# A change to a kernel

A Trainium2 kernel in Tile. Each change is traced through the code before it is run; then its result is given, and at the end why.

## The inputs

From the reference program:

~~~python
D_MODEL = 1024
BATCH = 1
SEQ = 512
DEPTH = 1
N_HEADS = 8
HEAD_DIM = 64
N_KV = 2
GQA = N_HEADS // N_KV
CMP_BLOCK = 32
CMP_STRIDE = 16
SLC_BLOCK = 64
N_SLC = 16
WINDOW = 512
Q_BLOCK = 128
SLC_Q_BLOCK = 64
FORCE_SCORE = 1e4
SCALE = 1.0 / math.sqrt(HEAD_DIM)
CONV_WIDTH = D_MODEL
CONV_K = 3
D_FF = 4 * D_MODEL
EPS = 1e-6
NEG_INF = -1e30
QW = N_HEADS * HEAD_DIM
KVW = N_KV * HEAD_DIM
SPLITS = (QW, KVW, KVW, KVW, KVW, KVW, KVW, 3 * N_HEADS,
          CONV_WIDTH, CONV_WIDTH, CONV_WIDTH, D_MODEL, D_MODEL)
PROJ_WIDTH = sum(SPLITS)
SPLIT_POINTS = tuple(int(v) for v in np.cumsum(SPLITS)[:-1])
kernel_name = "hybrid_nsa_shortconv_gated_block"
_drawn_inputs = setup_inputs
def setup_inputs(seed: int = 0) -> dict:
    key = jax.random.key(seed)
    ks = jax.random.split(key, 16)
    nrm = jax.random.normal
    L = DEPTH
    return {
        "x": nrm(ks[0], (BATCH, SEQ, D_MODEL), jnp.float32),
        "norm1_g": 1.0 + 0.1 * nrm(ks[1], (L, D_MODEL), jnp.float32),
        "w_in": nrm(ks[2], (L, D_MODEL, PROJ_WIDTH), jnp.float32) * D_MODEL ** -0.5,
        "q_norm_g": 1.0 + 0.1 * nrm(ks[3], (L, HEAD_DIM), jnp.float32),
        "k_norm_g": 1.0 + 0.1 * nrm(ks[4], (L, 3, HEAD_DIM), jnp.float32),
        "cmp_pos_k": 0.1 * nrm(ks[5], (L, CMP_BLOCK, HEAD_DIM), jnp.float32),
        "cmp_pos_v": 0.1 * nrm(ks[6], (L, CMP_BLOCK, HEAD_DIM), jnp.float32),
        "w_cmp_k": nrm(ks[7], (L, CMP_BLOCK * HEAD_DIM, HEAD_DIM), jnp.float32) * (CMP_BLOCK * HEAD_DIM) ** -0.5,
        "w_cmp_v": nrm(ks[8], (L, CMP_BLOCK * HEAD_DIM, HEAD_DIM), jnp.float32) * (CMP_BLOCK * HEAD_DIM) ** -0.5,
        "conv_w": nrm(ks[9], (L, CONV_K, CONV_WIDTH), jnp.float32) * CONV_K ** -0.5,
        "w_branch_a": nrm(ks[10], (L, QW, D_MODEL), jnp.float32) * QW ** -0.5,
        "w_branch_b": nrm(ks[11], (L, CONV_WIDTH, D_MODEL), jnp.float32) * CONV_WIDTH ** -0.5,
        "w_out": nrm(ks[12], (L, D_MODEL, D_MODEL), jnp.float32) * D_MODEL ** -0.5,
        "norm2_g": 1.0 + 0.1 * nrm(ks[13], (L, D_MODEL), jnp.float32),
        "w_up": nrm(ks[14], (L, D_MODEL, D_FF), jnp.float32) * D_MODEL ** -0.5,
        "w_down": nrm(ks[15], (L, D_FF, D_MODEL), jnp.float32) * D_FF ** -0.5,
    }
def setup_inputs(seed=0):
    import zlib
    import numpy as np
    out = dict(_drawn_inputs(seed))
    spreads = {}
    factors = {'q_norm_g': 3.747, 'k_norm_g': 4.887, 'cmp_pos_k': 8.0}
    for name, (base, spread) in spreads.items():
        noise = np.random.default_rng([zlib.crc32(name.encode()), seed]).standard_normal(out[name].shape)
        drawn = base * np.exp(spread * noise) if base else spread * noise
        out[name] = __import__('jax').numpy.asarray(drawn.astype(out[name].dtype))
    for name, factor in factors.items():
        out[name] = (out[name] * factor).astype(out[name].dtype)
    return out
~~~

## The kernel

This version passes the check below. Parts that the changes do not touch are left out, as marked.

~~~python
from contextlib import ExitStack
import concourse.bass as bass
import concourse.tile as tile
from concourse import mybir
F32 = mybir.dt.float32
F32R = mybir.dt.float32r
AF = mybir.ActivationFunctionType
ALU = mybir.AluOpType
AX = mybir.AxisListType
PSUM = bass.MemoryType.PSUM
P = 128
S = 512
DM = 1024
NH = 8
HD = 64
NT = S // P
NKO = DM // P
# ... lines 18 to 24 stand in the diff
C_QS, C_SL, C_ID, C_DD, C_DC, C_MK = 60, 68, 76, 204, 716, 844
C_ALL = 972
class Weights:
    def __init__(self, nc, raw, hl, flat, sizes):
        self.nc, self.raw, self.hl, self.flat = nc, raw, hl, flat
        self.sizes = sizes
        self.offs = [0]
        for n in sizes:
            self.offs.append(self.offs[-1] + P * n)
# ... lines 34 to 39 stand in the diff
            k, n = self.nl, self.sizes[self.nl]
            t = self.raw.tile([P, WMAX], F32, name="w_raw", tag="w_raw")
            src = self.flat[self.offs[k] : self.offs[k] + P * n].rearrange("(p n) -> p n", p=P)
# ... lines 43 to 61 stand in the diff
def layer(tc, flat, sizes, x, cst, wck, wcv, g1, g2, out):
    nc = tc.nc
    top = ExitStack()
    def pool(name, bufs=1, psum=False, side=None):
        kw = dict(name=name, bufs=bufs, reuse_waits="tile")
        if psum:
            kw["space"] = PSUM
        if side:
            kw["side"] = side
        es = ExitStack()
        p = es.enter_context(tc.tile_pool(**kw))
        return p, es.close
    top.enter_context(tc.manual_schedule())
    cp, close_cp = pool("cp")
    wraw, close_wraw = pool("wraw", 3)
    whl, close_whl = pool("whl", 4)
    xtp, close_xtp = pool("xtp")
# ... lines 79 to 103 stand in the diff
    xh = xtp.tile([P, NKO, S], F32R, name="xh")
    xl = xtp.tile([P, NKO, S], F32R, name="xl")
    def rms_scale(dst, ss, n):
        nc.vector.tensor_scalar(dst, ss, 1.0 / n, EPS, op0=ALU.mult, op1=ALU.add)
# ... lines 108 to 118 stand in the diff
            for k in range(4):
                ko = 4 * kk + k
                nc.tensor.transpose(pt[:, k, :], src[:, ko * P : (ko + 1) * P], ident)
            h = hi[:, 4 * kk : 4 * kk + 4, c * P : (c + 1) * P]
            nc.scalar.activation(h, pt, AF.Copy)
            nc.vector.tensor_tensor(
                lo[:, 4 * kk : 4 * kk + 4, c * P : (c + 1) * P], pt, h.bitcast(F32), ALU.subtract
            )
    def mm3(ps, a, b, start, stop):
        nc.tensor.matmul(ps, a[0], b[0], start=start, stop=False)
        nc.tensor.matmul(ps, a[0], b[1], start=False, stop=False)
        nc.tensor.matmul(ps, a[1], b[0], start=False, stop=stop)
    q_sb = pre.tile([P, NT, 512], F32, name="q_sb")
    q_ss = cp.tile([P, NT, NH], F32, name="q_ss")
    sq = pre.tile([P, 512], F32, name="sq")
# ... lines 134 to 143 stand in the diff
    for c in range(NT):
        ps = ps_acc.tile([P, 512], F32, name="acc", tag="acc")
        for kp in range(4):
            hi, lo = W.get(kp)
            for k in range(2):
# ... lines 149 to 155 stand in the diff
        nc.vector.tensor_reduce(
            q_ss[:, c, :], sq.rearrange("p (h d) -> p h d", d=HD), AX.X, ALU.add
        )
# ... lines 159 to 165 stand in the diff
    zp, close_zp = pool("zp", side="right")
# ... lines 167 to 179 stand in the diff
    V = qkv.tile([P, NT, 4, 2, HD], F32R, name="V")
    KS1 = [qkv.tile([P, S], F32R, name=f"KS1_{i}") for i in range(4)]
    KS2 = [qkv.tile([P, S], F32R, name=f"KS2_{i}") for i in range(4)]
    QS = [qkv.tile([P, S], F32R, name=f"QS_{h}") for h in range(NH)]
    gq8 = cp.tile([P, NH], F32, name="gq8")
# ... lines 185 to 217 stand in the diff
            nc.tensor.transpose(pt[:, c, :], q_sb[:, c, hp * P : (hp + 1) * P], ident)
        flat_pt = pt.rearrange("p c t -> p (c t)")
        for e in range(2):
            h = 2 * hp + e
            a, b = slice(e * HD, (e + 1) * HD), slice((1 - e) * HD, (2 - e) * HD)
            sc = gq8[a, h : h + 1]
            nc.scalar.activation(QS[h][a, :], flat_pt[a, :], AF.Copy, scale=sc)
            nc.vector.scalar_tensor_tensor(
                QS[h][b, :], flat_pt[a, :], sc, QS[h][a, :].bitcast(F32),
                op0=ALU.mult, op1=ALU.subtract,
            )
    def k_item(i):
        pt = ps_tr.tile([P, 4, P], F32, name="ptr", tag="tr")
        for c in range(NT):
            nc.tensor.transpose(
                pt[:, c, :], kn[:, c, i, :, :].rearrange("p a d -> p (a d)"), ident
            )
        flat_pt = pt.rearrange("p c t -> p (c t)")
        sc = cs[:, C_GK + 1 + i // 2 : C_GK + 2 + i // 2]
        nc.scalar.activation(KS1[i], flat_pt, AF.Copy, scale=sc)
# ... lines 238 to 324 stand in the diff
            vcn[:, 1, :], ps[:64, :HD], vcn[:, 0, :].bitcast(F32), ALU.subtract
        )
        for g in range(2):
            for r in range(4):
                dst = VC[32 * r : 32 * r + 32, g, :, :]
                src = vcn[32 * g : 32 * g + 32, :, :].bitcast(F32)
                if r % 2:
                    nc.vector.tensor_copy(dst, src)
                else:
                    nc.scalar.activation(dst, src, AF.Copy)
    def cmp_kt():
# ... lines 336 to 508 stand in the diff
        nc.gpsimd.memset(u[:, 0:2], 0.0)
# ... lines 510 to 531 stand in the diff
    oh = bp.tile([P, 4, S], F32R, name="oh")
    ol = bp.tile([P, 4, S], F32R, name="ol")
    mp, close_mp = pool("mp", side="right")
    mh = mp.tile([P, NKO, S], F32R, name="mh")
    ml = mp.tile([P, NKO, S], F32R, name="ml")
    gp, close_gp = pool("gp", 2)
    def split(hi, lo, src):
        nc.scalar.activation(hi, src, AF.Copy)
        nc.vector.tensor_tensor(lo, src, hi.bitcast(F32), ALU.subtract)
# ... lines 541 to 547 stand in the diff
            ci += 1
            if n == 0 and i == 0:
                for k in range(4):
                    split(oh[:, k, :], ol[:, k, :], oT[:, k, :])
# ... lines 552 to 565 stand in the diff
    hl = hp_.tile([P, NKO, S], F32R, name="hl")
    x1 = [hp_.tile([P, DM], F32, name=f"x1_{c}") for c in range(NT)]
    np_, close_np = pool("np")
    g2b = np_.tile([P, DM], F32, name="g2b")
    junk2 = np_.tile([P, 512], F32, name="junk2")
    hn = [np_.tile([P, DM], F32, name=f"hn{b}") for b in range(2)]
    st2 = cp.tile([P, NT, 2], F32, name="st2")
# ... lines 573 to 580 stand in the diff
    def res_add(c, nh, ps):
        v = x1[c][:, nh * 512 : (nh + 1) * 512]
        nc.vector.tensor_tensor(v, ps, v, ALU.add)
        return v
    def tok_gemm(ci, act, koff, after, tok_outer):
        if not tok_outer:
            acc = [ps_acc.tile([P, 512], F32, name="acc", tag="acc") for _ in range(NT)]
            for kp in range(4):
                hi, lo = W.get(ci + kp)
# ... lines 590 to 600 left out
                ps = ps_acc.tile([P, 512], F32, name="acc", tag="acc")
# ... lines 602 to 613 left out
        nc.scalar.activation(junk2, v, AF.Square, accum_out=st2[:, c, 0:1])
    def o_second(c, ps):
        v = res_add(c, 1, ps)
        nc.scalar.activation(junk2, v, AF.Square, accum_out=st2[:, c, 1:2])
# ... lines 618 to 628 left out
    up, close_up = pool("up", 2)
    rp, close_rp = pool("rp", 2)
    def new_act():
        return (
            up.tile([P, NKO, S], F32R, name="uh", tag="uh"),
            up.tile([P, NKO, S], F32R, name="ul", tag="ul"),
        )
    def act_evac(ps, act, f):
        r = rp.tile([P, S], F32, name="r", tag="r")
        nc.scalar.activation(r, ps, AF.Relu)
        nc.vector.scalar_tensor_tensor(r, ps, 0.0, r, op0=ALU.max, op1=ALU.mult)
# ... lines 640 to 656 stand in the diff
            res_add(c, nh, ps)
        return f
    def out_evac(nh):
        def f(c, ps):
            v = res_add(c, nh, ps)
            nc.sync.dma_start(out[c * P : (c + 1) * P, nh * 512 : (nh + 1) * 512], v)
        return f
    for g in range(4):
        nxt = None
        if g < 3:
            nxt = new_act()
            up_group(ci, nxt)
            ci += 8
        for nh in range(2):
            last = g == 3
# ... lines 672 to 678 stand in the diff
    import numpy as np
    out = []
    def add(m):
        k, n = m.shape
        out.append(np.ascontiguousarray(m.reshape(k // P, P, n).transpose(1, 0, 2)).reshape(P, -1))
    def cols(w, c0, n=P):
# ... lines 685 to 696 stand in the diff
    for n in range(NKO):
        add(cols(w_in, GA0 + n * P))
        add(cols(w_in, GB0 + n * P))
        add(cols(w_a, n * P))
        add(cols(w_b, n * P))
    for nh in range(2):
        for kp in range(4):
            add(w_out[256 * kp : 256 * kp + 256, 512 * nh : 512 * nh + 512])
# ... lines 705 to 717 left out
    sizes = [a.shape[1] for a in out]
# ... lines 719 to 724 left out
    sl = np.broadcast_to(2.0 ** -(h + 1.0), (P, NH)).astype(f)
# ... lines 726 to 728 left out
    dd = np.where(dist >= 0, -dist, NEG).astype(f)
# ... lines 730 to 733 left out
    dc = np.where(ok, -dist, NEG).astype(f).reshape(P, -1)
    mk = ok.astype(f).reshape(P, -1)
    return qs, sl, np.eye(P, dtype=f), dd, dc, mk
# ... lines 737 to 741 left out
    flat, sizes = _chunks(
        a["w_in"][0], a["w_branch_a"][0], a["w_branch_b"][0], a["w_out"][0], a["w_up"][0], a["w_down"][0]
    )
# ... lines 745 to 750 left out
    cw = a["conv_w"][0].reshape(3, NKO, P).transpose(2, 1, 0).reshape(P, 24)
    cst = np.concatenate(
        [pos(a["cmp_pos_k"][0]), pos(a["cmp_pos_v"][0]), gq, gk, cw, *_constants()], axis=1
    )
# ... lines 755 to 771 left out
~~~

## The check

Each version is built for the chip and then run in the instruction-level simulator with its race detector on. The run must end, and the outputs must be finite and agree with the reference within bounds. A version can fail by a data race, a semaphore race, a deadlock, NaN or inf, wrong values, a read of memory that it has not written, or a refusal by the build. The simulator fills memory that was never written with NaN and refuses most reads of bytes that still belong to an earlier tile. Tile gives a tile its slot at its first write; tiles of one tag take their slots in the order in which the code first writes them, while other ready work may be reordered; a deadlock over slots is found when the kernel is built. The race detector takes semaphore waits and drains, with what follows from them, as order. Queue order serves between TensorE's matmuls and transposes, except in the row-tile case below; on another engine it does not order a compute instruction's write after an earlier compute instruction's read, whatever the distance. It also counts as data races, when nothing orders them, two engines on one PSUM bank and 32-partition quadrant, reads included; two matmuls from different row tiles of one tiling mode into one bank and quadrant; and two Pool instructions in which different Q7 cores both read or both write the same 16 partitions, the cores being counted from each operand's start partition. A wait on an engine's compute instruction covers its earlier compute instructions. Most reads of SBUF or PSUM bytes last written under another tensor's name are refused, padding included.

## Change 1, to the kernel above

~~~diff
--- before.py
+++ after.py
@@ -18,7 +18,7 @@
 NFF = 4 * DM // P
 EPS = 1e-6
 NEG = -1.0e30
-WMAX = 1072
+WMAX = 1024
 Q0, KC0, VC0, KS0, VS0, KW0, VW0, G0 = 0, 512, 640, 768, 896, 1024, 1152, 1280
 CB0, CC0, CX0, GA0, GB0 = 1304, 2328, 3352, 4376, 5400
 C_POSK, C_POSV, C_GQ, C_GK, C_CW = 0, 16, 32, 33, 36
@@ -34,6 +34,7 @@
         self.loaded = {}
         self.parts = {}
         self.nl = 0
+        self.step = 0
         self.ns = 0
     def load_to(self, i):
         while self.nl <= min(i, len(self.sizes) - 1):
@@ -43,19 +44,31 @@
             self.nc.sync.dma_start(t[:, :n], src)
             self.loaded[k] = t
             self.nl += 1
-    def split_to(self, i):
-        nc = self.nc
-        while self.ns <= min(i, len(self.sizes) - 1):
-            k, n = self.ns, self.sizes[self.ns]
+    def split_step(self):
+        nc, k = self.nc, self.ns
+        if k >= len(self.sizes):
+            return
+        n = self.sizes[k]
+        if self.step == 0:
             self.load_to(k)
-            t = self.loaded.pop(k)
             hi = self.hl.tile([P, WMAX], F32R, name="w_hi", tag="w_hi")
             lo = self.hl.tile([P, WMAX], F32R, name="w_lo", tag="w_lo")
-            nc.scalar.activation(hi[:, :n], t[:, :n], AF.Copy)
-            nc.vector.tensor_tensor(lo[:, :n], t[:, :n], hi[:, :n].bitcast(F32), ALU.subtract)
             self.parts[k] = (hi, lo)
+        hi, lo = self.parts[k]
+        t = self.loaded[k]
+        v = slice(0, n // 2) if self.step < 2 else slice(n // 2, n)
+        if self.step % 2 == 0:
+            nc.scalar.activation(hi[:, v], t[:, v], AF.Copy)
+        else:
+            nc.vector.tensor_tensor(lo[:, v], t[:, v], hi[:, v].bitcast(F32), ALU.subtract)
+        self.step = (self.step + 1) % 4
+        if self.step == 0:
+            self.loaded.pop(k)
             self.ns += 1
             self.load_to(self.ns + 2)
+    def split_to(self, i):
+        while self.ns <= min(i, len(self.sizes) - 1):
+            self.split_step()
     def get(self, i):
         self.split_to(i)
         return self.parts[i]
@@ -79,25 +92,27 @@
     qkv, close_qkv = pool("qkv")
     sp, close_sp = pool("sp", side="right")
     pre, close_pre = pool("pre")
-    ps_tr, close_ps_tr = pool("ps_tr0", 4, psum=True, side="right")
-    ps_acc, close_ps_acc = pool("ps_acc0", 4, psum=True, side="right")
+    ps_t, close_ps_t = pool("ps_t", 2, psum=True, side="left")
+    ps_tr, close_ps_tr = pool("ps_tr", 2, psum=True, side="left")
+    ps_acc, close_ps_acc = pool("ps_acc0", 4, psum=True, side="left")
     W = Weights(nc, wraw, whl, flat, sizes)
     xs = [sp.tile([P, DM], F32, name=f"x{c}") for c in range(NT)]
     g1b = sp.tile([P, DM], F32, name="g1b")
     cs = cp.tile([P, C_ALL], F32, name="cs")
-    nc.sync.dma_start(xs[0], x[0:P, :])
-    nc.scalar.dma_start(g1b, g1.partition_broadcast(P))
-    nc.scalar.dma_start(cs, cst)
-    W.load_to(0)
-    nc.sync.dma_start(xs[1], x[P : 2 * P, :])
+    warm = cp.tile([P, 1], F32, name="warm")
+    nc.vector.memset(warm, 1.0)
+    nc.scalar.activation(warm, warm, AF.Sqrt)
+    def load_x(c):
+        nc.sync.dma_start(xs[c], x[c * P : (c + 1) * P, :])
+    for b in range(2):
+        nc.sync.dma_start(xs[0][:, b * 512 : b * 512 + 512], x[0:P, b * 512 : b * 512 + 512])
+    nc.sync.dma_start(g1b, g1.partition_broadcast(P))
+    nc.scalar.dma_start(cs[:, C_ID : C_ID + P], cst[:, C_ID : C_ID + P])
     W.load_to(1)
-    nc.sync.dma_start(xs[2], x[2 * P : 3 * P, :])
-    nc.sync.dma_start(xs[3], x[3 * P : 4 * P, :])
+    load_x(1)
     W.load_to(2)
     wck_t = pre.tile([P, 16, HD], F32, name="wck_t")
     wcv_t = pre.tile([P, 16, HD], F32, name="wcv_t")
-    nc.scalar.dma_start(wck_t, wck.rearrange("p (l e) -> p l e", e=HD))
-    nc.scalar.dma_start(wcv_t, wcv.rearrange("p (l e) -> p l e", e=HD))
     ident = cs[:, C_ID : C_ID + P]
     junk = sp.tile([P, DM], F32, name="junk")
     st1 = cp.tile([P, NT], F32, name="st1")
@@ -108,11 +123,22 @@
         nc.scalar.activation(dst, dst, AF.Sqrt)
         nc.vector.reciprocal(dst, dst)
     def norm_chunk(c):
-        nc.scalar.activation(junk, xs[c], AF.Square, accum_out=st1[:, c : c + 1])
-        rms_scale(st1[:, c : c + 1], st1[:, c : c + 1], DM)
-        nc.vector.scalar_tensor_tensor(
-            xs[c], xs[c], st1[:, c : c + 1], g1b, op0=ALU.mult, op1=ALU.mult
-        )
+        ss = st1[:, c : c + 1]
+        if c == 0:
+            nc.scalar.activation(junk[:, :512], xs[c][:, :512], AF.Square, accum_out=ss)
+            nc.vector.tensor_tensor_reduce(
+                junk[:, 512:], xs[c][:, 512:], xs[c][:, 512:], 1.0, 0.0,
+                op0=ALU.mult, op1=ALU.add, accum_out=warm,
+            )
+            nc.vector.tensor_tensor(ss, ss, warm, ALU.add)
+        else:
+            nc.scalar.activation(junk, xs[c], AF.Square, accum_out=ss)
+        rms_scale(ss, ss, DM)
+        for b in range(2):
+            v = slice(b * 512, b * 512 + 512)
+            nc.vector.scalar_tensor_tensor(
+                xs[c][:, v], xs[c][:, v], ss, g1b[:, v], op0=ALU.mult, op1=ALU.mult
+            )
     def transpose_chunk(psp, src, hi, lo, c):
         for kk in range(2):
             pt = psp.tile([P, 4, P], F32, name="ptr", tag="tr")
@@ -134,10 +160,15 @@
     norm_chunk(0)
     W.split_to(0)
     transpose_chunk(ps_tr, xs[0], xh, xl, 0)
-    for c in range(1, NT):
-        norm_chunk(c)
-        W.split_to(c)
-        transpose_chunk(ps_tr, xs[c], xh, xl, c)
+    load_x(2)
+    load_x(3)
+    nc.sync.dma_start(cs[:, :C_ID], cst[:, :C_ID])
+    nc.sync.dma_start(cs[:, C_ID + P :], cst[:, C_ID + P :])
+    nc.sync.dma_start(wck_t, wck.rearrange("p (l e) -> p l e", e=HD))
+    nc.sync.dma_start(wcv_t, wcv.rearrange("p (l e) -> p l e", e=HD))
+    W.split_to(1)
+    norm_chunk(1)
+    W.split_to(3)
     def xpart(ko, c):
         t = slice(c * P, (c + 1) * P)
         return xh[:, ko, t], xl[:, ko, t]
@@ -149,7 +180,11 @@
                 ko = 2 * kp + k
                 w = slice(k * 512, (k + 1) * 512)
                 mm3(ps, xpart(ko, c), (hi[:, w], lo[:, w]), ko == 0, ko == NKO - 1)
-            if c == NT - 1:
+            if kp == 1 and c + 1 < NT:
+                transpose_chunk(ps_tr, xs[c + 1], xh, xl, c + 1)
+                if c + 2 < NT:
+                    norm_chunk(c + 2)
+            if c == NT - 1 and kp < 3:
                 W.split_to(4 + kp)
         nc.scalar.activation(q_sb[:, c, :], ps, AF.Copy)
         nc.scalar.activation(sq, ps, AF.Square)
@@ -159,7 +194,7 @@
     rms_scale(q_ss, q_ss, HD)
     for c in range(NT):
         v = q_sb[:, c, :].rearrange("p (h d) -> p h d", d=HD)
-        nc.vector.tensor_tensor(
+        (nc.gpsimd if c % 2 else nc.vector).tensor_tensor(
             v, v, q_ss[:, c, :].unsqueeze(2).to_broadcast([P, NH, HD]), ALU.mult
         )
     close_sp()
@@ -167,13 +202,63 @@
     cvp, close_cvp = pool("cvp", 2, side="right")
     items = []
     pos = [0]
+    due = []
+    def later(k, fn):
+        due.append((pos[0] + k, fn))
     def slot():
         pos[0] += 1
+        for d in [d for d in due if d[0] <= pos[0]]:
+            due.remove(d)
+            d[1]()
         if items and items[0][0] <= pos[0]:
             items.pop(0)[1]()
     def drain():
-        while items:
-            items.pop(0)[1]()
+        while items or due:
+            slot()
+    def tile_t(ci, rhs, nko, psp, tag="acc"):
+        ps = psp.tile([P, S], F32, name="acc", tag=tag)
+        tile_t_into(ps, ci, rhs, nko)
+        return ps
+    def tile_t_into(ps, ci, rhs, nko, n0=0, n1=S, ahead=2):
+        hi, lo = W.get(ci)
+        for ko in range(nko):
+            w = slice(ko * P, (ko + 1) * P)
+            mm3(
+                ps[:, n0:n1],
+                (hi[:, w], lo[:, w]),
+                (rhs[0][:, ko, n0:n1], rhs[1][:, ko, n0:n1]),
+                ko == 0,
+                ko == nko - 1,
+            )
+            if W.ns <= ci + ahead and ko % 2 == 0:
+                W.split_step()
+            slot()
+        W.split_to(ci + ahead)
+    KAB = {}
+    for nm in ("ka", "kb", "va", "vb"):
+        KAB[nm] = pre.tile([P, 8, 2, 32], F32, name=nm)
+        if nm[1] == "b":
+            nc.gpsimd.memset(KAB[nm][:, :, :, 31:32], 0.0)
+    def cmp_rows(ps, nm, cpos):
+        k = 0
+        for half, ab in enumerate("ab"):
+            dst = KAB[nm + ab]
+            n = 32 - half
+            for g in range(2):
+                for par in range(2):
+                    o = slice(par * HD, (par + 1) * HD)
+                    src = ps[g * HD : (g + 1) * HD, :].rearrange(
+                        "d (c l two) -> d two l c", two=2, l=8
+                    )[:, par, :, half:]
+                    pp = cs[o, cpos + 8 * half : cpos + 8 * half + 8]
+                    k += 1
+                    later(k // 2, lambda d=dst[o, :, g, 0:n], src=src, pp=pp, n=n: nc.vector.tensor_tensor(
+                        d, src, pp.unsqueeze(2).to_broadcast([HD, 8, n]), ALU.add
+                    ))
+    ci = 4
+    ps = tile_t(ci, (xh, xl), NKO, ps_t)
+    ci += 1
+    cmp_rows(ps, "k", C_POSK)
     kn = pre.tile([P, NT, 4, 2, HD], F32, name="kn")
     k_ss = cp.tile([P, NT, 4], F32, name="k_ss")
     gates = cp.tile([P, NT, 24], F32, name="gates")
@@ -185,33 +270,6 @@
     nc.vector.tensor_scalar(
         gq8, cs[:, C_QS : C_QS + NH], cs[:, C_GQ : C_GQ + 1], None, op0=ALU.mult
     )
-    def kv_gemm(ci, slots):
-        acc = [ps_acc.tile([P, 512], F32, name="acc", tag="acc") for _ in range(NT)]
-        for half in range(2):
-            hi, lo = W.get(ci + half)
-            W.split_to(ci + half + 2)
-            for k in range(4):
-                ko = 4 * half + k
-                w = slice(k * 268, (k + 1) * 268)
-                for c in range(NT):
-                    mm3(acc[c][:, :268], xpart(ko, c), (hi[:, w], lo[:, w]), ko == 0, ko == NKO - 1)
-                if slots:
-                    slot()
-        return acc
-    acc = kv_gemm(4, False)
-    for c in range(NT):
-        kraw = acc[c][:, :256].rearrange("p (b d) -> p b d", d=HD)
-        nc.scalar.activation(sq[:, :256], acc[c][:, :256], AF.Square)
-        nc.scalar.activation(kn[:, c, :, 0, :], kraw, AF.Copy)
-        nc.scalar.activation(gates[:, c, 0:12], acc[c][:, 256:268], AF.Copy)
-        nc.vector.tensor_reduce(
-            k_ss[:, c, :], sq[:, :256].rearrange("p (b d) -> p b d", d=HD), AX.X, ALU.add
-        )
-    rms_scale(k_ss, k_ss, HD)
-    for c in range(NT):
-        r = k_ss[:, c, :].unsqueeze(2).to_broadcast([P, 4, HD])
-        nc.vector.tensor_tensor(kn[:, c, :, 1, :], kn[:, c, :, 0, :], r, ALU.mult)
-        nc.vector.tensor_tensor(kn[:, c, :, 0, :], kn[:, c, :, 0, :], r, ALU.mult)
     def q_item(hp):
         pt = ps_tr.tile([P, 4, P], F32, name="ptr", tag="tr")
         for c in range(NT):
@@ -238,87 +296,24 @@
         nc.vector.scalar_tensor_tensor(
             KS2[i], flat_pt, sc, KS1[i].bitcast(F32), op0=ALU.mult, op1=ALU.subtract
         )
-    for hp in range(4):
-        items.append((0, lambda hp=hp: q_item(hp)))
-    for i in range(4):
-        items.append((0, lambda i=i: k_item(i)))
-    acc = kv_gemm(6, True)
-    for c in range(NT):
-        vraw = acc[c][:, :256].rearrange("p (b d) -> p b d", d=HD)
-        nc.scalar.activation(V[:, c, :, 0, :], vraw, AF.Copy)
-        nc.vector.tensor_tensor(
-            V[:, c, :, 1, :], vraw, V[:, c, :, 0, :].bitcast(F32), ALU.subtract
-        )
-        nc.scalar.activation(gates[:, c, 12:24], acc[c][:, 256:268], AF.Copy)
-    def tile_t(ci, rhs, nko, psp, tag="acc", off=0, slots=(), n0=0, n1=S):
-        ps = psp.tile([P, S], F32, name="acc", tag=tag)
-        tile_t_into(ps, ci, rhs, nko, off, slots, n0, n1)
-        return ps
-    def tile_t_into(ps, ci, rhs, nko, off=0, slots=(), n0=0, n1=S, ahead=2):
-        hi, lo = W.get(ci)
-        W.split_to(ci + ahead)
-        for ko in range(nko):
-            w = slice(off + ko * P, off + (ko + 1) * P)
-            mm3(
-                ps[:, n0:n1],
-                (hi[:, w], lo[:, w]),
-                (rhs[0][:, ko, n0:n1], rhs[1][:, ko, n0:n1]),
-                ko == 0,
-                ko == nko - 1,
-            )
-            if ko in slots:
-                slot()
-    KAB = {}
-    for nm in ("ka", "kb", "va", "vb"):
-        KAB[nm] = pre.tile([P, 8, 2, 32], F32, name=nm)
-        if nm[1] == "b":
-            nc.gpsimd.memset(KAB[nm][:, :, :, 31:32], 0.0)
-    def cmp_rows(ps, nm, cpos):
-        for half, ab in enumerate("ab"):
-            dst = KAB[nm + ab]
-            n = 32 - half
-            for g in range(2):
-                for par in range(2):
-                    o = slice(par * HD, (par + 1) * HD)
-                    src = ps[g * HD : (g + 1) * HD, :].rearrange(
-                        "d (c l two) -> d two l c", two=2, l=8
-                    )[:, par, :, half:]
-                    pp = cs[o, cpos + 8 * half : cpos + 8 * half + 8]
-                    nc.vector.tensor_tensor(
-                        dst[o, :, g, 0:n], src, pp.unsqueeze(2).to_broadcast([HD, 8, n]), ALU.add
-                    )
-    ci = 8
-    for nm, cpos in (("k", C_POSK), ("v", C_POSV)):
-        ps = tile_t(ci, (xh, xl), NKO, ps_acc, slots=(2, 5))
-        cmp_rows(ps, nm, cpos)
-        ci += 1
-    while items:
-        slot()
-    close_ps_acc()
-    close_ps_tr()
-    ps_acc, close_ps_acc = pool("ps_acc1", 3, psum=True, side="right")
-    ps_tr, close_ps_tr = pool("ps_tr1", 2, psum=True, side="right")
-    ps_sc, close_ps_sc = pool("ps_sc", 2, psum=True, side="right")
-    ps_pv, close_ps_pv = pool("ps_pv", 1, psum=True, side="right")
     kcn = cp.tile([64, 2, HD], F32, name="kcn")
     vcn = cp.tile([64, 2, HD], F32R, name="vcn")
     kc_ss = cp.tile([64, 1], F32, name="kc_ss")
-    KC1 = qkv.tile([P, 64], F32R, name="KC1")
-    KC2 = qkv.tile([P, 64], F32R, name="KC2")
+    KC = qkv.tile([P, 2, 2, 32], F32R, name="KC")
     VC = qkv.tile([P, 2, 2, HD], F32R, name="VC")
     def compress(ps, nm, w):
         for l in range(16):
             src = KAB[nm + "ab"[l // 8]][:, l % 8, :, :].rearrange("p g c -> p (g c)")
             nc.tensor.matmul(ps, src, w[:, l, :], start=(l == 0), stop=(l == 15))
     def cmp_k():
-        ps = ps_sc.tile([P, S], F32, name="sc", tag="sc")
+        ps = ps_tr.tile([P, S], F32, name="ptr", tag="tr")
         compress(ps[:64, :HD], "k", wck_t)
         nc.scalar.activation(kcn[:, 0, :], ps[:64, :HD], AF.Square, accum_out=kc_ss)
         rms_scale(kc_ss, kc_ss, HD)
         for a in range(2):
             nc.vector.tensor_scalar(kcn[:, a, :], ps[:64, :HD], kc_ss, None, op0=ALU.mult)
     def cmp_v():
-        ps = ps_sc.tile([P, S], F32, name="sc", tag="sc")
+        ps = ps_tr.tile([P, S], F32, name="ptr", tag="tr")
         compress(ps[:64, :HD], "v", wcv_t)
         nc.scalar.activation(vcn[:, 0, :], ps[:64, :HD], AF.Copy)
         nc.vector.tensor_tensor(
@@ -336,173 +331,224 @@
         pt = ps_tr.tile([P, 4, P], F32, name="ptr", tag="tr")
         nc.tensor.transpose(pt[:, 0, :64], kcn.rearrange("p a d -> p (a d)"), ident[:64, :64])
         sc = cs[:, C_GK : C_GK + 1]
-        nc.scalar.activation(KC1, pt[:, 0, :64], AF.Copy, scale=sc)
+        src = pt[:, 0, :64].rearrange("p (g c) -> p g c", g=2)
+        nc.scalar.activation(KC[:, :, 0, :], src, AF.Copy, scale=sc)
         nc.vector.scalar_tensor_tensor(
-            KC2, pt[:, 0, :64], sc, KC1.bitcast(F32), op0=ALU.mult, op1=ALU.subtract
-        )
-    att = {}
-    def open_att():
-        close_pre()
-        ap, close_ap = pool("att")
-        att["close"] = close_ap
-        att["pc"] = [ap.tile([P, NH, 32], F32, name=f"pc{c}") for c in range(NT)]
-        att["pct"] = [
-            [ap.tile([P, S], F32R, name=f"pct{g}{i}") for i in range(2)] for g in range(2)
-        ]
-        att["p"] = [
-            [ap.tile([P, P * (c + 1)], F32, name=f"p{b}_{c}") for c in range(NT)] for b in range(2)
-        ]
-        att["pt"] = []
-        for b in range(2):
-            hl = [ap.tile([P, 1408], F32R, name=f"pt{b}{i}") for i in range(2)]
-            for t in hl:
-                nc.gpsimd.memset(t[:, 0:P].bitcast(F32), 0.0)
-            att["pt"].append(hl)
-        nc.scalar.activation(gates, gates, AF.Exp, scale=-1.0)
-        nc.vector.tensor_scalar(gates, gates, 1.0, None, op0=ALU.add)
-        nc.vector.reciprocal(gates, gates)
+            KC[:, :, 1, :], src, sc, KC[:, :, 0, :].bitcast(F32), op0=ALU.mult, op1=ALU.subtract
+        )
+    def kv_gemm(ci):
+        acc = [ps_acc.tile([P, 512], F32, name="acc", tag="acc") for _ in range(NT)]
+        for kp in range(4):
+            hi, lo = W.get(ci + kp)
+            W.split_to(ci + kp + 2)
+            for k in range(2):
+                ko = 2 * kp + k
+                w = slice(k * 268, (k + 1) * 268)
+                for c in range(NT):
+                    mm3(acc[c][:, :268], xpart(ko, c), (hi[:, w], lo[:, w]), ko == 0, ko == NKO - 1)
+                slot()
+        return acc
+    p0 = pos[0]
+    for hp in range(4):
+        items.append((p0 + 1 + 2 * hp, lambda hp=hp: q_item(hp)))
+    items.append((p0 + 11, cmp_k))
+    items.append((p0 + 23, cmp_kt))
+    acc = kv_gemm(ci)
+    ci += 4
+    for c in range(NT):
+        kraw = acc[c][:, :256].rearrange("p (b d) -> p b d", d=HD)
+        nc.scalar.activation(sq[:, :256], acc[c][:, :256], AF.Square)
+        nc.scalar.activation(kn[:, c, :, 0, :], kraw, AF.Copy)
+        nc.scalar.activation(gates[:, c, 0:12], acc[c][:, 256:268], AF.Copy)
+        nc.vector.tensor_reduce(
+            k_ss[:, c, :], sq[:, :256].rearrange("p (b d) -> p b d", d=HD), AX.X, ALU.add
+        )
+    rms_scale(k_ss, k_ss, HD)
+    for c in range(NT):
+        r = k_ss[:, c, :].unsqueeze(2).to_broadcast([P, 4, HD])
+        nc.vector.tensor_tensor(kn[:, c, :, 1, :], kn[:, c, :, 0, :], r, ALU.mult)
+        nc.gpsimd.tensor_tensor(kn[:, c, :, 0, :], kn[:, c, :, 0, :], r, ALU.mult)
+    ps = tile_t(ci, (xh, xl), NKO, ps_t)
+    ci += 1
+    cmp_rows(ps, "v", C_POSV)
+    kt = items.pop()
+    for i in range(4):
+        items.append((p0 + 16 + 2 * i, lambda i=i: k_item(i)))
+    items.append(kt)
+    items.append((p0 + 24, cmp_v))
+    acc = kv_gemm(ci)
+    ci += 4
+    for c in range(NT):
+        vraw = acc[c][:, :256].rearrange("p (b d) -> p b d", d=HD)
+        nc.scalar.activation(gates[:, c, 12:24], acc[c][:, 256:268], AF.Copy)
+        nc.scalar.activation(V[:, c, :, 0, :], vraw, AF.Copy)
+        nc.vector.tensor_tensor(
+            V[:, c, :, 1, :], vraw, V[:, c, :, 0, :].bitcast(F32), ALU.subtract
+        )
+    drain()
+    close_ps_acc()
+    close_pre()
+    ps_sc, close_ps_sc = pool("ps_sc", 3, psum=True, side="left")
+    ps_pv, close_ps_pv = pool("ps_pv", 1, psum=True, side="left")
+    ap, close_ap = pool("att")
+    pcs = [ap.tile([P, NH, 32], F32, name=f"pc{c}") for c in range(NT)]
+    pct = [[ap.tile([P, S], F32R, name=f"pct{g}{i}") for i in range(2)] for g in range(2)]
+    pbuf = [
+        [ap.tile([P, P * (c + 1)], F32, name=f"p{b}_{c}") for c in range(NT)] for b in range(2)
+    ]
+    ptb = [[ap.tile([P, 1408], F32R, name=f"pt{b}{i}") for i in range(2)] for b in range(2)]
+    for t in ptb[0] + ptb[1]:
+        nc.gpsimd.memset(t[:, 0:P].bitcast(F32), 0.0)
+    nc.scalar.activation(gates, gates, AF.Exp, scale=-1.0)
+    nc.vector.tensor_scalar(gates, gates, 1.0, None, op0=ALU.add)
+    nc.vector.reciprocal(gates, gates)
     cst_s = cp.tile([P, NT, NH], F32, name="cst_s")
     def cmp_scores(c):
-        if c == 0:
-            open_att()
         t = slice(c * P, (c + 1) * P)
-        ps = ps_sc.tile([P, NH, 32], F32, name="scc", tag="sc")
+        ps = ps_sc.tile([P, NH, 2, 32], F32, name="scc", tag="sc")
         for h in range(NH):
             g = h // 4
             nc.tensor.matmul(
-                ps[:, h, :], QS[h][:, t], KC1[:, g * 32 : g * 32 + 32], start=True, stop=False
-            )
-            nc.tensor.matmul(
-                ps[:, h, :], QS[h][:, t], KC2[:, g * 32 : g * 32 + 32], start=False, stop=True
-            )
-        pc = att["pc"][c]
+                ps[:, h, :, :], QS[h][:, t], KC[:, g, :, :].rearrange("p a c -> p (a c)"),
+                start=True, stop=True,
+            )
+        pc = pcs[c]
         s = cst_s[:, c, :]
         dc = cs[:, C_DC + 32 * c : C_DC + 32 * c + 32].unsqueeze(1).to_broadcast([P, NH, 32])
         mk = cs[:, C_MK + 32 * c : C_MK + 32 * c + 32].unsqueeze(1).to_broadcast([P, NH, 32])
         sl = cs[:, C_SL : C_SL + NH].unsqueeze(2).to_broadcast([P, NH, 32])
         sb = s.unsqueeze(2).to_broadcast([P, NH, 32])
-        nc.vector.tensor_tensor(pc, ps, dc, ALU.add)
+        nc.vector.tensor_tensor(pc, ps[:, :, 0, :], dc, ALU.add)
+        nc.vector.tensor_tensor(pc, ps[:, :, 1, :], pc, ALU.add)
         nc.vector.tensor_reduce(s, pc, AX.X, ALU.max)
-        nc.vector.tensor_tensor(pc, pc, sb, ALU.subtract)
-        nc.vector.tensor_tensor(pc, pc, sl, ALU.mult)
-        nc.scalar.activation(pc, pc, AF.Exp)
-        nc.vector.tensor_tensor(pc, pc, mk, ALU.mult)
-        nc.vector.tensor_reduce(s, pc, AX.X, ALU.add)
-        nc.vector.tensor_scalar(s, s, 1.0e-30, None, op0=ALU.max)
-        nc.vector.reciprocal(s, s)
-        nc.vector.tensor_tensor(s, s, gates[:, c, 0:NH], ALU.mult)
-        nc.vector.tensor_tensor(pc, pc, sb, ALU.mult)
+        nc.gpsimd.tensor_tensor(pc, pc, sb, ALU.subtract)
+        nc.gpsimd.tensor_tensor(pc, pc, sl, ALU.mult)
+        def second():
+            nc.scalar.activation(pc, pc, AF.Exp)
+            nc.gpsimd.tensor_tensor(pc, pc, mk, ALU.mult)
+        def third():
+            nc.vector.tensor_reduce(s, pc, AX.X, ALU.add)
+            nc.vector.tensor_scalar(s, s, 1.0e-30, None, op0=ALU.max)
+            nc.vector.reciprocal(s, s)
+            nc.vector.tensor_tensor(s, s, gates[:, c, 0:NH], ALU.mult)
+            nc.gpsimd.tensor_tensor(pc, pc, sb, ALU.mult)
+        later(3, second)
+        later(6, third)
     def cmp_pt(g):
         pt = ps_tr.tile([P, 4, P], F32, name="ptr", tag="tr")
         for c in range(NT):
             nc.tensor.transpose(
-                pt[:, c, :],
-                att["pc"][c][:, 4 * g : 4 * g + 4, :].rearrange("p r c -> p (r c)"),
-                ident,
+                pt[:, c, :], pcs[c][:, 4 * g : 4 * g + 4, :].rearrange("p r c -> p (r c)"), ident
             )
         flat_pt = pt.rearrange("p c t -> p (c t)")
-        hi, lo = att["pct"][g]
+        hi, lo = pct[g]
         nc.scalar.activation(hi, flat_pt, AF.Copy)
         nc.vector.tensor_tensor(lo, flat_pt, hi.bitcast(F32), ALU.subtract)
     units = [(h, br) for h in range(NH) for br in range(2)]
     nst = cp.tile([P, 2, 2, NT], F32, name="nst")
     oT = zp.tile([P, 4, S], F32, name="oT")
-    def u_scores(u):
+    pv_now = [None]
+    def u_scores(u, c):
         h, br = units[u]
         i = br * 2 + h // 4
-        slope = 2.0 ** -(h + 1)
-        p = att["p"][u % 2]
+        p = pbuf[u % 2]
         mn, sm = nst[:, u % 2, 0, :], nst[:, u % 2, 1, :]
-        for c in range(NT):
-            n = P * (c + 1)
-            nn = max(n, 256)
-            t = slice(c * P, (c + 1) * P)
-            ps = ps_sc.tile([P, S], F32, name="sc", tag="sc")
-            nc.tensor.matmul(ps[:, :nn], QS[h][:, t], KS1[i][:, :nn], start=True, stop=False)
-            nc.tensor.matmul(ps[:, :nn], QS[h][:, t], KS2[i][:, :nn], start=False, stop=True)
-            dd = cs[:, C_DD + S - n : C_DD + S]
-            nc.vector.tensor_tensor_reduce(
-                p[c], ps[:, :n], dd, -slope, 3.0e38,
-                op0=ALU.add, op1=ALU.min, accum_out=mn[:, c : c + 1],
-            )
+        n = P * (c + 1)
+        nn = max(n, 256)
+        t = slice(c * P, (c + 1) * P)
+        ps = ps_sc.tile([P, S], F32, name="sc", tag="sc")
+        nc.tensor.matmul(ps[:, :nn], QS[h][:, t], KS1[i][:, :nn], start=True, stop=False)
+        nc.tensor.matmul(ps[:, :nn], QS[h][:, t], KS2[i][:, :nn], start=False, stop=True)
+        dd = cs[:, C_DD + S - n : C_DD + S]
+        nc.vector.tensor_tensor_reduce(
+            p[c], ps[:, :n], dd, -(2.0 ** -(h + 1)), 3.0e38,
+            op0=ALU.add, op1=ALU.min, accum_out=mn[:, c : c + 1],
+        )
+        def expo():
             nc.scalar.activation(
-                p[c], p[c], AF.Exp, scale=-1.0, bias=mn[:, c : c + 1],
-                accum_out=sm[:, c : c + 1],
-            )
-        nc.vector.tensor_scalar(sm, sm, 1.0e-30, None, op0=ALU.max)
-        nc.vector.reciprocal(sm, sm)
-        nc.vector.tensor_tensor(
-            sm, sm, gates[:, :, (br + 1) * NH + h], ALU.mult
-        )
-        for c in range(NT):
-            nc.gpsimd.tensor_scalar(
-                p[c], p[c], sm[:, c : c + 1], 1.0, op0=ALU.mult, op1=ALU.mult
-            )
+                p[c], p[c], AF.Exp, scale=-1.0, bias=mn[:, c : c + 1], accum_out=sm[:, c : c + 1]
+            )
+        def norm():
+            r = sm[:, c : c + 2]
+            nc.vector.tensor_scalar(r, r, 1.0e-30, None, op0=ALU.max)
+            nc.vector.reciprocal(r, r)
+            nc.vector.tensor_tensor(r, r, gates[:, c : c + 2, (br + 1) * NH + h], ALU.mult)
+            for k in (c + 1, c):
+                nc.gpsimd.tensor_scalar(
+                    p[k], p[k], sm[:, k : k + 1], 1.0, op0=ALU.mult, op1=ALU.mult
+                )
+        later(1, expo)
+        if c % 2 == 0:
+            later(3, norm)
     PT_AT = {3: 128, 2: 256, 1: 512, 0: 896}
-    def u_trans(u):
-        p = att["p"][u % 2]
-        hi, lo = att["pt"][u % 2]
-        for grp in ((3, 2), (1,), (0,)):
-            pt = ps_tr.tile([P, S], F32, name="ptu", tag="tr")
-            n = 0
-            for j in grp:
-                for c in range(j, NT):
-                    nc.tensor.transpose(pt[:, n : n + P], p[c][:, j * P : (j + 1) * P], ident)
-                    n += P
-            at = slice(PT_AT[grp[0]], PT_AT[grp[0]] + n)
-            nc.scalar.activation(hi[:, at], pt[:, :n], AF.Copy)
-            nc.vector.tensor_tensor(lo[:, at], pt[:, :n], hi[:, at].bitcast(F32), ALU.subtract)
-    def u_pv(u):
+    def u_trans(u, grp):
+        p = pbuf[u % 2]
+        pth, ptl = ptb[u % 2]
+        pt = ps_tr.tile([P, S], F32, name="ptu", tag="tr")
+        n = 0
+        for j in grp:
+            for c in range(j, NT):
+                nc.tensor.transpose(pt[:, n : n + P], p[c][:, j * P : (j + 1) * P], ident)
+                n += P
+        at = slice(PT_AT[grp[0]], PT_AT[grp[0]] + n)
+        nc.scalar.activation(pth[:, at], pt[:, :n], AF.Copy)
+        later(1, lambda: nc.vector.tensor_tensor(
+            ptl[:, at], pt[:, :n], pth[:, at].bitcast(F32), ALU.subtract
+        ))
+    def u_pv(u, js):
         h, br = units[u]
-        g, r = h // 4, h % 4
-        if br == 0:
-            att["pv"] = ps_pv.tile([P, S], F32, name="pv", tag="pv")
-        pv = att["pv"]
-        hi, lo = att["pt"][u % 2]
-        for j in range(NT):
-            if j == 3:
-                at, q0 = 0, 256
-            else:
-                at, q0 = PT_AT[j], j * P
+        g = h // 4
+        pth, ptl = ptb[u % 2]
+        if br == 0 and js[0] == 0:
+            pv_now[0] = ps_pv.tile([P, S], F32, name="pv", tag="pv")
+        pv = pv_now[0]
+        for j in js:
+            at, q0 = (0, 256) if j == 3 else (PT_AT[j], j * P)
             w = S - q0
             v = V[:, j, br * 2 + g, :, :].rearrange("p a d -> p (a d)")
             nc.tensor.matmul(
-                pv[:, q0:], v, hi[:, at : at + w], start=(br == 0 and j == 0), stop=False
+                pv[:, q0:], v, pth[:, at : at + w], start=(br == 0 and j == 0), stop=False
             )
             nc.tensor.matmul(
-                pv[:HD, q0:], v[:, :HD], lo[:, at : at + w], start=False, stop=False
-            )
-        if br == 1:
-            rr = slice(32 * r, 32 * r + 32)
-            v = VC[rr, g, :, :].rearrange("p a d -> p (a d)")
-            chi, clo = att["pct"][g]
-            nc.tensor.matmul(pv[:HD, :], v[:, :HD], clo[rr, :], start=False, stop=False)
-            nc.tensor.matmul(pv, v, chi[rr, :], start=False, stop=True)
-            up = cvp.tile([HD, S], F32, name="pv_up", tag="pv_up", bufs=1)
-            nc.scalar.activation(up, pv[HD:, :], AF.Copy)
-            nc.vector.tensor_tensor(
-                oT[(h % 2) * HD : (h % 2 + 1) * HD, h // 2, :], pv[:HD, :], up, ALU.add
-            )
-    p0 = pos[0]
-    items.append((p0 + 2, cmp_k))
-    items.append((p0 + 4, cmp_v))
-    items.append((0, cmp_kt))
-    for c in range(NT):
-        items.append((p0 + 8, lambda c=c: cmp_scores(c)))
+                pv[:HD, q0:], v[:, :HD], ptl[:, at : at + w], start=False, stop=False
+            )
+    def u_fin(u):
+        h = units[u][0]
+        g, r = h // 4, h % 4
+        pv = pv_now[0]
+        rr = slice(32 * r, 32 * r + 32)
+        v = VC[rr, g, :, :].rearrange("p a d -> p (a d)")
+        chi, clo = pct[g]
+        nc.tensor.matmul(pv[:HD, :], v[:, :HD], clo[rr, :], start=False, stop=False)
+        nc.tensor.matmul(pv, v, chi[rr, :], start=False, stop=True)
+        up = cvp.tile([HD, S], F32, name="pv_up", tag="pv_up", bufs=1)
+        nc.scalar.activation(up, pv[HD:, :], AF.Copy)
+        nc.vector.tensor_tensor(
+            oT[(h % 2) * HD : (h % 2 + 1) * HD, h // 2, :], pv[:HD, :], up, ALU.add
+        )
+    nu = len(units)
     seq = []
-    nu = len(units)
     for u in range(nu + 2):
-        if u < nu:
-            seq.append(lambda u=u: u_scores(u))
-        if u == 0:
-            seq.append(lambda: cmp_pt(0))
-        if u == 1:
-            seq.append(lambda: cmp_pt(1))
+        s = [lambda c=c, u=u: u_scores(u, c) for c in (3, 2, 1, 0)] if u < nu else []
+        t, f = [], []
         if 1 <= u <= nu:
-            seq.append(lambda u=u - 1: u_trans(u))
+            t = [lambda g=g, v=u - 1: u_trans(v, g) for g in ((3, 2), (1,), (0,))]
         if u >= 2:
-            seq.append(lambda u=u - 2: u_pv(u))
-    items.extend((0, f) for f in seq)
+            f = [lambda j=j, v=u - 2: u_pv(v, j) for j in ((0, 1), (2, 3))]
+            if units[u - 2][1]:
+                f.append(lambda v=u - 2: u_fin(v))
+        for k in range(4):
+            seq += s[k : k + 1]
+            if k:
+                seq += t[k - 1 : k]
+            if u < 2 and k % 2:
+                seq.append(lambda c=2 * u + k // 2: cmp_scores(c))
+        seq += f[:2]
+        if u == 3:
+            seq += [lambda g=g: cmp_pt(g) for g in range(2)]
+        seq += f[2:]
+    step = (3 * NKO * NKO - 14) / len(seq)
+    items.extend((pos[0] + 5 + int(i * step), x) for i, x in enumerate(seq))
     z = zp.tile([P, NKO, S], F32, name="z")
     us = [cvp.tile([P, S + 2], F32, name=f"u{b}", bufs=1) for b in range(2)]
     for u in us:
@@ -510,22 +556,27 @@
     for j in range(NKO):
         u = us[j % 2]
         cw = [cs[:, C_CW + 3 * j + k : C_CW + 3 * j + k + 1] for k in range(3)]
-        ps = tile_t(ci, (xh, xl), NKO, ps_acc, slots=(1, 4, 6))
         c_sb = cvp.tile([P, S], F32, name="c_sb", tag="c_sb", bufs=1)
-        nc.scalar.activation(c_sb, ps, AF.Copy)
-        ps = tile_t(ci + 1, (xh, xl), NKO, ps_acc, slots=(1, 4, 6))
-        nc.vector.tensor_tensor(u[:, 2:], ps, c_sb, ALU.mult)
         y = cvp.tile([P, S], F32, name="y", tag="y", bufs=1)
-        nc.gpsimd.tensor_scalar(y, u[:, 2:], cw[2], 1.0, op0=ALU.mult, op1=ALU.mult)
-        nc.vector.scalar_tensor_tensor(y, u[:, 1 : S + 1], cw[1], y, op0=ALU.mult, op1=ALU.add)
-        nc.vector.scalar_tensor_tensor(y, u[:, 0:S], cw[0], y, op0=ALU.mult, op1=ALU.add)
-        ps = tile_t(ci + 2, (xh, xl), NKO, ps_acc, slots=(1, 4, 6))
-        nc.vector.tensor_tensor(z[:, j, :], ps, y, ALU.mult)
+        ps_c = tile_t(ci, (xh, xl), NKO, ps_t)
+        later(1, lambda c_sb=c_sb, ps=ps_c: nc.scalar.activation(c_sb, ps, AF.Copy))
+        ps_x = tile_t(ci + 1, (xh, xl), NKO, ps_t)
+        def conv_u(u=u, y=y, c_sb=c_sb, ps=ps_x, cw=cw):
+            nc.vector.tensor_tensor(u[:, 2:], ps, c_sb, ALU.mult)
+            nc.gpsimd.tensor_scalar(y, u[:, 2:], cw[2], 1.0, op0=ALU.mult, op1=ALU.mult)
+        def conv_y(k, u=u, y=y, cw=cw):
+            nc.vector.scalar_tensor_tensor(
+                y, u[:, k : k + S], cw[k], y, op0=ALU.mult, op1=ALU.add
+            )
+        later(1, conv_u)
+        later(4, lambda f=conv_y: f(1))
+        later(6, lambda f=conv_y: f(0))
+        ps_b = tile_t(ci + 2, (xh, xl), NKO, ps_t)
+        later(1, lambda j=j, y=y, ps=ps_b: nc.vector.tensor_tensor(z[:, j, :], ps, y, ALU.mult))
         ci += 3
     drain()
-    for f in (close_ps_pv, close_ps_sc, close_ps_tr, close_ps_acc, att["close"], close_cvp, close_qkv):
+    for f in (close_ps_pv, close_ps_sc, close_ap, close_cvp, close_qkv):
         f()
-    ps_acc, close_ps_acc = pool("ps_acc2", 8, psum=True, side="right")
     bp, close_bp = pool("bp")
     zh = bp.tile([P, NKO, S], F32R, name="zh")
     zl = bp.tile([P, NKO, S], F32R, name="zl")
@@ -541,7 +592,7 @@
     for n in range(NKO):
         sg = []
         for i in range(2):
-            ps = tile_t(ci, (xh, xl), NKO, ps_acc)
+            ps = tile_t(ci, (xh, xl), NKO, ps_t)
             s = gp.tile([P, S], F32, name=f"sg{i}", tag=f"sg{i}")
             nc.scalar.activation(s, ps, AF.Sigmoid)
             sg.append(s)
@@ -552,14 +603,14 @@
             if n == 0 and i == 1:
                 for k in range(NKO):
                     split(zh[:, k, :], zl[:, k, :], z[:, k, :])
-        ps = tile_t(ci, (oh, ol), 4, ps_acc)
+        ps = tile_t(ci, (oh, ol), 4, ps_t)
         nc.vector.tensor_tensor(sg[0], ps, sg[0], ALU.mult)
-        ps = tile_t(ci + 1, (zh, zl), NKO, ps_acc)
+        ps = tile_t(ci + 1, (zh, zl), NKO, ps_t)
         nc.vector.tensor_tensor(sg[1], ps, sg[1], ALU.mult)
         nc.vector.tensor_tensor(sg[0], sg[0], sg[1], ALU.add)
         split(mh[:, n, :], ml[:, n, :], sg[0])
         ci += 2
-    for f in (close_gp, close_bp, close_xtp, close_ps_acc):
+    for f in (close_gp, close_bp, close_xtp):
         f()
     hp_, close_hp = pool("hp")
     hh = hp_.tile([P, NKO, S], F32R, name="hh")
@@ -573,8 +624,7 @@
     for c in range(NT):
         nc.scalar.dma_start(x1[c], x[c * P : (c + 1) * P, :])
     nc.scalar.dma_start(g2b, g2.partition_broadcast(P))
-    ps_acc, close_ps_acc = pool("ps_acc3", 4, psum=True, side="right")
-    ps_tr, close_ps_tr = pool("ps_tr3", 4, psum=True, side="right")
+    ps_acc, close_ps_acc = pool("ps_acc3", 4, psum=True, side="left")
     def part(t, ko, c):
         s = slice(c * P, (c + 1) * P)
         return t[0][:, ko, s], t[1][:, ko, s]
@@ -640,17 +690,20 @@
         split(act[0][:, f, :], act[1][:, f, :], r)
     def up_group(ci, act, f0=0):
         for f in range(f0, 8):
-            act_evac(tile_t(ci + f, (hh, hl), NKO, ps_acc, slots=()), act, f)
+            act_evac(tile_t(ci + f, (hh, hl), NKO, ps_t), act, f)
     act = new_act()
-    pss = [ps_acc.tile([P, S], F32, name="acc", tag="acc") for _ in range(2)]
+    pss = [ps_acc.tile([P, S], F32, name="acc", tag="acc") for _ in range(4)]
     for half in range(2):
-        for f in range(2):
-            tile_t_into(pss[f], ci + f, (hh, hl), NKO, n0=256 * half, n1=256 * half + 256, ahead=1 if f == 0 else 2)
+        for f in range(4):
+            tile_t_into(
+                pss[f], ci + f, (hh, hl), NKO, n0=256 * half, n1=256 * half + 256, ahead=0
+            )
+            if half:
+                W.split_to(ci + 4 + f)
+                act_evac(pss[f], act, f)
         if half == 0:
             transpose_chunk(ps_tr, hn[(NT - 1) % 2], hh, hl, NT - 1)
-    for f in range(2):
-        act_evac(pss[f], act, f)
-    up_group(ci, act, 2)
+    up_group(ci, act, 4)
     ci += 8
     def add_evac(nh):
         def f(c, ps):
@@ -672,7 +725,7 @@
             tok_gemm(ci, act, 0, (out_evac if last else add_evac)(nh), last and nh == 1)
             ci += 4
         act = nxt
-    for f in (close_rp, close_up, close_np, close_hp, close_ps_tr, close_ps_acc, close_whl, close_wraw, close_cp):
+    for f in (close_rp, close_up, close_np, close_hp, close_ps_acc, close_ps_tr, close_ps_t, close_whl, close_wraw, close_cp):
         f()
     top.close()
 def _chunks(w_in, w_a, w_b, w_out, w_up, w_down):
@@ -685,12 +738,11 @@
         return w[:, c0 : c0 + n]
     for kp in range(4):
         add(w_in[256 * kp : 256 * kp + 256, Q0 : Q0 + 512])
-    for a, b, g in ((KS0, KW0, G0), (VS0, VW0, G0 + 12)):
+    for c0, a, b, g in ((KC0, KS0, KW0, G0), (VC0, VS0, VW0, G0 + 12)):
+        add(cols(w_in, c0))
         m = np.concatenate([cols(w_in, a), cols(w_in, b), cols(w_in, g, 12)], axis=1)
-        add(m[:512])
-        add(m[512:])
-    add(cols(w_in, KC0))
-    add(cols(w_in, VC0))
+        for kp in range(4):
+            add(m[256 * kp : 256 * kp + 256])
     for j in range(NKO):
         for c0 in (CC0, CX0, CB0):
             add(cols(w_in, c0 + j * P))
~~~

### Trace

1. Hunks, in order.
   - `WMAX` goes from 1072 to 1024.
   - `split_to` becomes four-part `split_step` (hi half 0, lo half 0, hi half 1, lo half 1).
   - PSUM pools become `ps_t` 2, `ps_tr` 2 and `ps_acc` 4 banks. Input loads are reordered, `cs` arrives in three DMAs, and `warm` is new.
   - `norm_chunk` works in halves, and c == 0 uses `tensor_tensor_reduce`.
   - Q loop: transposes of chunk c+1 sit inside chunk c's loop.
   - `slot`/`later`/`drain` defer work. `tile_t`, `KAB` and `cmp_rows` move up.
   - `kv_gemm` uses four 536-wide chunks. `KC` replaces `KC1`/`KC2`.
   - Attention is split into smaller items: `ps_sc` 3, `ps_pv` 1, deferred exps and normalisations, some tensor ops on Pool.
   - Conv evacuations are deferred. Gate, merge and up GEMMs use `ps_t`. The first four up tiles use four `ps_acc` banks.
   - `_chunks` is reordered.

2. Weight widths. Q chunks are 2*512 = 1024, kv chunks 2*268 = 536, `cols(w_in, c0)` 8*128 = 1024, `w_a` 4*128 = 512, `w_out` 2*512 = 1024. Old 1072 was 4*268. The w_up and w_down chunk lines are left out, but `tile_t` over 8 ko reads 1024 columns and `tok_gemm` reads four chunks per 512-column half. All printed widths fit.

3. Chunk order. Q is 0-3, KC 4, K 5-8, VC 9, V 10-13, conv from 14 in CC, CX, CB order. The consumers run `ci = 4`, +1, +4, +1, +4, giving 14. They agree.

4. Can the weight slots deadlock? `whl` has 4 per tag, `wraw` 3.
   - Q phase: chunks 0-3 are held through c = 3. `W.split_to(4 + kp)` comes after the kp matmuls of c = 3, so chunk 4 replaces 0, 5 replaces 1, 6 replaces 2; ns = 7.
   - `tile_t(4)`: ns 7 > 6, no step. `kv_gemm(5)` kp 0: `split_to(7)` replaces 3, finished. kp 3: chunk 10 replaces 6, finished.
   - `tile_t(9)`: ns = 11 <= 11, four steps at ko 0, 2, 4, 6; chunk 11 replaces 7.
   - With nko = 4 only two steps run, and the closing `W.split_to(ci + ahead)` finishes the chunk.
   - Raw: `load_to(self.ns + 2)` follows the last read of k, so load k+3 takes k's slot.
   Every replaced tile has its last reader already emitted.

5. The sync queue: x0 halves, g1b, w0, w1, x1, w2, w3 (waits for split 0), x2, x3, rest of `cs`, wck, wcv. Split 0 needs only w0. The transposes of xs[0] need `ident`, loaded by the scalar queue. No cycle.

6. `norm_chunk(0)`: ACT sums columns 0-511 into `ss`. The DVE reduce, with mult, scale 1.0, start 0.0 and add, sums the rest into `warm`, and the add joins them. `warm` was memset and square-rooted before, and Tile orders the rewrite. Chunk 1 is normalised before the loop; c = 0 transposes 1 and normalises 2, c = 1 does 2 and 3, c = 2 does 3. Each `xh` chunk is written before its matmuls read it.

7. PSUM budget. 2+2+4 = 8 banks; after `close_ps_acc()`, 2+2+3+1 = 8; later 2+2+4 = 8. Closing order is pv, sc and at the end acc, tr, t: stack order. The transposes in the Q loop use `ps_tr` banks, so their clearing of written bits cannot touch the open `acc` group.

8. Deferred reads of `ps_t`. `ps_c` is copied by `later(1, ...)`, in the first slot of the `ps_x` tile; `ps_b` then takes `ps_c`'s bank. The next `ps_c` takes `ps_x`'s bank, read by `conv_u` in `ps_b`'s first slot. For `cmp_rows`, k // 2 runs 0 to 4, so the last read is four slots on, within the 8-slot `kv_gemm`. No slot is needed before its last reader is emitted.
   `c_sb` and `y` have one buffer and `y`'s new `tile()` comes before the old `z` product. Tile assigns the slot at first write, and the next `conv_u` comes more than eight slots later. It closes.

9. Item times from p0. q_items at 1, 3, 5, 7; `cmp_k` at 11, after the k rows (p0+4). At p0+16 `items.pop()` returns the only entry left, `cmp_kt`. k_items pop at 17, 18, 20, 22; `cmp_kt` at 23; `cmp_v` at 24, after the v rows (p0+20). `kn` is normalised before p0+8. `drain()` empties everything before `close_pre()`.

10. `cmp_scores`. The tile is 8*2*32 = 512 fp32, one bank. Each head is one `start=True, stop=True` matmul of 64 columns. A later head clears bits of the whole bank, but the Trainium skill's PSUM page says only bits are cleared, not data, and no later matmul adds there. The out slice has dims 2 by 32 against a flattened 64; the element counts agree and the slice is contiguous. The two DVE adds each take one PSUM input, and the sum matches the old `KC1`/`KC2` accumulation up to rounding. The Pool operands `pc`, `sb`, `sl`, `mk` are all in SBUF.

11. Unit ordering. seq has 64 + 48 + 40 + 4 + 2 = 158 items; step = 178/158 = 1.127, at most one per slot.
   - Unit 0: scores c = 3, 2, 1, 0 at indices 0, 1, 3, 4, due at 5, 6, 8, 9. `norm` for 2, 3 runs at 9, for 0, 1 at 12. `u_trans(0, (3, 2))` is index 8, due at 14; `(1,)` is index 11, at 17.
   - Both exps of a pair are emitted before its `norm`: c = 3's first, c = 2's one slot after its scores.
   - Last unit: after c = 0 come t2, two pv items, fin, t0, t1, so `(1,)` is six items later against three slots.
   `p[u%2]` is rewritten in sequence u+2, after the transposes in u+1. `ptb[u%2]` is read by `u_pv` in u+2 and rewritten in u+3. Does `u_pv` meet unwritten `ptl`? The subtract is one slot after each transpose, ahead of pv in the next sequence; columns 0-127 come from the memset. Closed.

12. `cmp_pt` sits at u == 3 near index 33, before `u_fin(1)`. The last `third` follows `cmp_scores(3)` (index 14) by six slots. One `ps_pv` bank: unit 2's first pv item comes in u = 4, after `u_fin(1)` in u = 3. The row-tile matmuls of `u_fin` share one start row per head, with both SBUF operands at 32r.

13. `u_trans` and its one-slot-late `lo` subtract: due entries run before the slot's next item, so a following `ps_tr` tile never precedes the release.

14. Pool additions: `q_sb`, `kn`, `pc` are SBUF operands starting at partition 0, so each core keeps its own 16 partitions. In `kn`, DVE reads copy 0 before Pool rewrites it, and Tile tracks that.

15. First up group: `pss` holds 4 of 4 banks; chunks ci to ci+3 stay resident with `ahead=0`. In half 1, `W.split_to(ci + 4 + f)` follows the last read of chunk ci+f. The second half's `start=True` clears bits on a finished first half only. `transpose_chunk` for token chunk 3 precedes half 1, its reader. `up_group(ci, act, 4)` finds ns = ci+8. The lines of `tok_gemm` are partly left out, and nothing printed holds its banks past their evacuation.

16. SBUF: `KC` is as large as `KC1` plus `KC2`; the weight pools shrink by 48*4*11 bytes; `warm` is one column.

17. Weighing: no fault found. The riskiest access is the transposes' read of `p` after deferred normalisation, closed by `later(3, norm)` against a distance of at least six items; next is the 2-by-32 matmul output. The forecast is that the version passes.

Verdict before the run: it passes the check (chance of passing: 80 in 100).

### Result

The version passed the check.

## Why change 1 passed

A near version read memory that it had not written, or went out of bounds:

~~~text
RuntimeError: Attempt to read data for sbuf tensor w_hi_539 (id: 83) accessed memory that's potentially conflicting with
  - w_hi_341 (line 54, 
~~~

From that version to this one (the hunks that bear on the fault; 12 others are left out):

~~~diff
--- before.py
+++ after.py
@@ -734,7 +739,6 @@
     for kp in range(4):
         add(w_in[256 * kp : 256 * kp + 256, Q0 : Q0 + 512])
-    add(cols(w_in, KC0))
-    add(cols(w_in, VC0))
-    for a, b, g in ((KS0, KW0, G0), (VS0, VW0, G0 + 12)):
+    for c0, a, b, g in ((KC0, KS0, KW0, G0), (VC0, VS0, VW0, G0 + 12)):
+        add(cols(w_in, c0))
         m = np.concatenate([cols(w_in, a), cols(w_in, b), cols(w_in, g, 12)], axis=1)
         for kp in range(4):
~~~

The likeliest break was the order of weight chunks against the order of their users. The users run `tile_t(ci, ...)` on 4, `kv_gemm` on 5 to 8, `tile_t` on 9 and `kv_gemm` on 10 to 13. The loop `for c0, a, b, g in ((KC0, KS0, KW0, G0), (VC0, VS0, VW0, G0 + 12))` with `add(cols(w_in, c0))` emits in that order: KC at 4, four K chunks, VC at 9, four V chunks.

No hunk shown changes the users, and the near version adds KC, then VC, then all K and V chunks. Chunk 9 is then the fourth K chunk, 2 * 268 = 536 columns wide. The split writes only a chunk's own `n` columns, while `tile_t` with `NKO` reads 1024. At ko = 4 the slice 512:640 passes column 536. With four `w_hi` slots, chunk 9 follows chunk 5, there the 1024-wide VC, so the tail still carries the older tile's bytes. The message matches: `w_hi_539` read over `w_hi_341`; that these are chunks 9 and 5 is likely, since it gives no chunk numbers.

The deciding rule is the check's: most reads of bytes last written under another tensor's name are refused. Here each user reads only columns that its own chunk wrote.

On a chip. No chip run of this version is shown, and a pass in the simulator leaves that open.

The trace in hindsight. Step 3 decided it: the list "KC 4, K 5-8, VC 9, V 10-13" against `ci` is the very line on which the near version fails, and step 2's widths complete it. Step 17 named other accesses as riskiest.

Step 9 is false in "`kn` is normalised before p0+8": the first `kv_gemm` calls `slot()` eight times, p0+1 to p0+8, and the normalisation is emitted after it, before p0+9. The k_items at p0+17 and later still follow it.

Steps 2 and 15 rested in part on left-out lines: the w_up and w_down chunks and part of `tok_gemm`. The pass settles those doubts in the simulator.

To carry over. When a change reorders weight chunks of unequal width that share rotating slots, list producer order against consumer index, and compare each consumer's read width with the columns its chunk wrote.
